# A change to a kernel

A Trainium2 kernel in raw Bass. Each change is traced through the code before it is run; then its result is given, and at the end why.

## The inputs

From the reference program:

~~~python
D_MODEL = 1024
BATCH = 1
SEQ = 1024
DEPTH = 2
GRID_W = 64
CTX_LEN = 256
CONV_WIDTH = 3
D_CONV = 512
N_DIFF_HEADS = 4
DIFF_QK_DIM = 64
DIFF_V_DIM = 128
D_ATTN = N_DIFF_HEADS * DIFF_V_DIM
N_FOURIER_GROUPS = 8
FOURIER_GROUP = D_MODEL // N_FOURIER_GROUPS
D_FF = 4 * D_MODEL
Q_BLOCK = 128
ROPE_BASE = 10000.0
LN_EPS = 1e-6
SUBLN_EPS = 1e-5
DEEPNORM_ALPHA = (2.0 * DEPTH) ** 0.25
DEEPNORM_BETA = (8.0 * DEPTH) ** -0.25
N_EVEN = (DEPTH + 1) // 2
N_ODD = DEPTH // 2
COL_CONV = 3 * D_CONV
COL_Q = N_DIFF_HEADS * 2 * DIFF_QK_DIM
COL_K = N_DIFF_HEADS * 2 * DIFF_QK_DIM
COL_V = D_ATTN
Q0 = COL_CONV
K0 = Q0 + COL_Q
V0 = K0 + COL_K
D_IN = V0 + COL_V
DEPTH_2 = 1
N_META = 16
D_MIX = D_MODEL
D_POOL = D_MIX // 4
POOL_WINDOWS = (2, 4, 8, 16)
POOL_GROUPS = len(POOL_WINDOWS)
POOL_GW = D_POOL // POOL_GROUPS
D_CONV_2 = D_MIX // 4
CONV_K = 31
D_RNN = D_MIX - D_POOL - D_CONV_2
RG_HEADS = 8
RG_HD = D_RNN // RG_HEADS
RG_CONV_K = 4
RG_C = 8.0
D_FF_2 = 4 * D_MODEL
def setup_inputs(seed=0):
    out = dict(first_inputs(seed))
    for name, value in second_inputs(seed + 1).items():
        if name != "x":
            out[name + "_2"] = value
    return out
def setup_inputs(seed=0):
    import zlib
    import numpy as np
    out = dict(_drawn_inputs(seed))
    spreads = {}
    factors = {'ctx': 4.651,
     'ada_b': 4.2,
     'lambda_qk': 8.0,
     'subln_g': 8.0,
     'convb_dw_b_2': 6.079,
     'convb_ln_g_2': 3.813,
     'convb_ln_b_2': 8.0,
     'rg_b_a_2': 31.682,
     'rg_b_x_2': 8.0,
     'pool_scale_2': 3.05}
    for name, (base, spread) in spreads.items():
        noise = np.random.default_rng([zlib.crc32(name.encode()), seed]).standard_normal(out[name].shape)
        drawn = base * np.exp(spread * noise) if base else spread * noise
        out[name] = __import__('jax').numpy.asarray(drawn.astype(out[name].dtype))
    for name, factor in factors.items():
        out[name] = (out[name] * factor).astype(out[name].dtype)
    return out
~~~

## The kernel

This version passes the check below. Parts that the changes do not touch are left out, as marked.

~~~python
import math
from contextlib import ExitStack
import numpy as np
import concourse.bass as bass
from concourse import mybir
P = 128
F32 = mybir.dt.float32
F32R = mybir.dt.float32r
ALU = mybir.AluOpType
ACT = mybir.ActivationFunctionType
AX_X = mybir.AxisListType.X
T = 1024
D = 1024
TT = T // P
KT = D // P
# ... lines 16 to 35 left out
UNIT = 1024
# ... lines 37 to 53 left out
    start, at, groups = {}, 0, []
# ... lines 55 to 64 left out
class Signal:
    def __init__(self, sem, step, of):
        self.sem, self.step, self.of = sem, step, of
        self.count, self.value = 0, {}
    def inc(self, *key):
        self.count += self.step
        if key and key in self.value and self.value[key] != self.count:
            raise ValueError(f"{self.sem} {key} is signalled twice or in another order")
        self.value[key] = self.count
        return self.sem, self.step
    def also(self, *key):
        self.value[key] = self.count
    def at(self, *key):
        if key not in self.value and not self.of.counting:
            raise KeyError(f"{self.sem} {key}")
        return self.sem, self.value.get(key, 0)
    def now(self):
        return self.sem, self.count
class Waits:
    def __init__(self, engine):
        self.engine, self.seen = engine, {}
    def wait_ge(self, sem, value):
        if value > self.seen.get(id(sem), 0):
            self.seen[id(sem)] = value
            self.engine.wait_ge(sem, value)
class Ring:
# ... lines 91 to 93 left out
    def clear(self):
        self.n, self.free = 0, [() for _ in range(self.size)]
# ... lines 96 to 99 left out
        for signal, of in self.free[slot]:
# ... lines 101 to 104 left out
    def of(self, *key):
        return self.where.get(key, 0)
# ... lines 107 to 111 left out
class Unit:
    def __init__(self, pieces, after=None, gate=None, zero=False, size=UNIT, ada=None, att=None,
                 two_phase=None):
        self.pieces, self.after, self.gate, self.zero = pieces, after, gate, zero
        self.size, self.ada, self.att, self.two_phase = size, ada, att, two_phase
        self.spot, self.before, self.left_by = None, [], ()
class Kernel:
# ... lines 119 to 136 left out
    def place(self, name, at, shape, dtype=F32):
        return self.nc.alloc_sbuf_tensor_at(name, shape, dtype, offset=self.base + at)
    def allocate(self):
        self.base = (self.nc.sbuf_base + 31) // 32 * 32
        self.col_at, self.col_groups, n_cols = vector_columns()
        at = 0
# ... lines 143 to 151 left out
        self.cc = sb("cc", [P, KT, 2])
# ... lines 153 to 164 left out
        self.temp_at = at
# ... lines 166 to 168 left out
        self.raw = [sb(f"raw{i}", [P, UNIT]) for i in range(N_RAW)]
        split_at = at
        self.split_slot = [sb(f"split{i}", [P, 2, UNIT], F32R) for i in range(N_SPLIT)]
# ... lines 172 to 174 left out
        h_at = at
# ... lines 176 to 181 left out
        self.row_b = sb("row_b", [P, D])
        KB = 1024
        place = self.place
        self.page = place("page", raw_at, [P, N_PAGE, 2, CH])
# ... lines 186 to 191 stand in the diff
        self.prob1 = [place(f"prob1{i}", h_at + (5 - i) * row, [P, KEYS]) for i in range(2)]
        self.PT = [place(f"PT{i}", h_at + (2 + i) * row, [P, KEYS // P, P]) for i in range(2)]
        self.prob0.append(place("prob02", u_at + 40 * KB, [P, KEYS]))
        self.KK = [place(f"KK{i}", split_at + i * 20 * KB, [P, 2, KEYS], F32R) for i in range(2)]
        self.V = [place(f"V{i}", split_at + (10 + 25 * i) * KB, [P, KEYS]) for i in range(2)]
        self.Q_hi = place("Q_hi", r_at, [P, 2, T], F32R)
        self.Q_lo = place("Q_lo", r_at + 8 * KB, [P, 2, T], F32R)
        self.O = [place(f"O{i}", u_at + (8 + 16 * i) * KB, [P, TPC, HEADS * P]) for i in range(NCH)]
        self.conv_gc = place("conv_gc", h_at, [P, T])
        self.gv = place("conv_gv", h_at + 4 * KB, [P, T + 2])
        self.cv = [place(f"conv_cv{i}", h_at + 8 * KB + 32 + i * 4 * KB, [P, T]) for i in range(2)]
        self.Uc_hi = place("Uc_hi", r_at, [P, KT, CTX], F32R)
        self.Uc_lo = place("Uc_lo", r_at + 8 * KB, [P, KT, CTX], F32R)
        self.rope_cos = place("rope_cos", r_at + 16 * KB, [P, T])
        self.rope_sin = place("rope_sin", r_at + 20 * KB, [P, T])
        self.stage = [place(f"stage{i}", r_at + 24 * KB + 2 * KB * i, [P, CH]) for i in range(4)]
        self.XHc = place("XHc", r_at, [P, CTT, D])
        self.ctx_raw = place("ctx_raw", r_at + 8 * KB, [P, CTT, D])
        self.ada_rows = place("ada_rows", r_at + 16 * KB, [P, 2, UNIT])
        self.conv_in = place("conv_in", r_at + 16 * KB, [P, 4, T])
        self.XHall = place("XHall", r_at, [P, TT, D])
        self.XF = place("XF", u_at + 32 * KB, [P, TT, D])
        fold = [P, KT, TPC, P]
        self.odd_fold = [place("odd_fold_hi", u_at, fold, F32R), place("odd_fold_lo", u_at + 16 * KB, fold, F32R)]
        self.odd_raw = place("odd_raw", u_at, fold)
        self.even_fold = place("even_fold", r_at, [P, 2, EVEN_TILES, D])
        temp_at = self.temp_at
        self.fold_temp = [place(f"fold_temp{i}", temp_at + 4 * KB * i, [P, D]) for i in range(2)]
        even = (4 * 2 * EVEN + 31) // 32 * 32
        self.odd_hi = place("odd_hi", u_at + 32 * KB, [P, KT, 2, CH // 2], F32R)
        self.odd_lo = place("odd_lo", u_at + 48 * KB, [P, KT, 2, CH // 2], F32R)
        self.even_hi = [place(f"even_hi{i}", temp_at + 2 * i * even, [P, 2, EVEN], F32R) for i in range(2)]
        self.even_lo = [place(f"even_lo{i}", temp_at + (2 * i + 1) * even, [P, 2, EVEN], F32R) for i in range(2)]
# ... lines 225 to 232 left out
        self.meta_hat = place("meta_hat", xc_at + 4 * KB, [META, D])
        assert xc_at + 24 * TM + 32 <= r_at + 44 * KB and self.base + at <= self.nc.sbuf_usable_end, (at, xc_at - r_at)
        half = [P, HALF_K, CH]
        self.pair_raw = [place(f"pair_raw{i}", r_at + (16 + 8 * i) * KB, [P, KT, 2, P]) for i in range(2)]
        self.stash = {(0, 0): place("stash00", r_at + 16 * KB, half), (0, 1): place("stash01", r_at + 24 * KB, half),
                      (1, 0): place("stash10", raw_at + 12 * KB, half), (1, 1): place("stash11", m_at, half)}
        self.row_sum = {"5": place("row_sum5", h_at, [P, 2, HALF_K, CH], F32R),
                        "6": place("row_sum6", h_at + 16 * KB, [P, 2, HALF_K, CH], F32R),
                        "3": place("row_sum3", r_at, [P, 2, HALF_K, CH], F32R)}
        self.even_raw = [place(f"even_raw{i}", u_at + 32 * i * KB, [P, 4, D]) for i in range(2)]
        self.last_weight = place("last_weight", u_at + 56 * KB, [P, 2, 2, CH], F32R)
        self.act_land = [place("act_land0", raw_at + 32 * KB, [P, 2, CH])] + [
            place(f"act_land{i}", u_at + (44 + 4 * i) * KB, [P, 2, CH]) for i in (1, 2)]
        self.tee = place("tee", u_at + 16 * KB, [P, SUPER, CH])
# ... lines 247 to 259 left out
        self.vec_turned, self.ada_summed, self.turned = s("vec_turned"), s("ada_summed"), s("turned")
        self.up_done, self.down_done = s("up_done"), s("down_done")
        self.gate_turned, self.pe_done, self.ada_taken = s("gate_turned"), s("pe_done"), s("ada_taken")
        self.cc_ok, self.rooted, self.hat_ok = s("cc_ok"), s("rooted"), s("hat_ok")
# ... lines 264 to 270 left out
        self.ada_x_ok, self.mod_ok, self.lo, self.gated_ok = s("ada_x_ok"), s("mod_ok"), s("lo"), s("gated_ok")
# ... lines 272 to 287 left out
        self.h_back = [d(f"h_back{i}") for i in range(TT)]
        self.pair_in = [d(f"pair_in{i}") for i in range(2)]
        self.act_in = [d(f"act_in{i}") for i in range(2)]
        self.act_land_in = [d(f"act_land_in{i}") for i in range(3)]
# ... lines 292 to 297 stand in the diff
        return self.cols[:, at:at + n]
    def bank(self, *key):
        return self.psum[:, self.banks.of(*key), :]
    def stored(self, *key):
        return self.store[self.stages.of(*key)].at(*key)
    def plan_units(self):
        a = self.a
        units = []
        def up(w, col):
            v = w[:, col:col + P].rearrange("(k p) m -> p k m", p=P)
# ... lines 308 to 314 stand in the diff
                units.append(Unit([(lambda r: r[:], a["ada_w"][layer, k * P:(k + 1) * P, part * UNIT:(part + 1) * UNIT])],
                                  ada=(layer, part, k)))
            del ada[:n]
        def mlp(name, w1, w2):
# ... lines 319 to 322 left out
        ada_units(2 * KT)
# ... lines 324 to 326 left out
        for i in range(4):
            up(w_in, K0 + i * P)
            ada_units(2)
        for i in range(4):
            v = w_in[2 * i * P:(2 * i + 2) * P, V0:V0 + 512].rearrange("(k p) n -> p k n", p=P)
            units.append(Unit([(lambda r: r[:].rearrange("p (k n) -> p k n", k=2), v)]))
# ... lines 333 to 339 stand in the diff
                    for e in range(2)]
        def queries(h):
            for half in range(2):
                units.append(Unit(twice(self.d_q, h, 0, half * CH, CH, 0) + twice(self.d_q, h, 1, half * CH, CH, CH),
# ... lines 344 to 361 left out
        for i in range(3):
            units.append(Unit([(lambda r: r[:], a["dft"][i])], size=CH if i == 1 else UNIT))
# ... lines 364 to 389 left out
        assert not ada
        order = {}
        for n, u in enumerate(units):
# ... lines 393 to 395 left out
            if u.ada:
# ... lines 397 to 404 left out
        self.first, at = {}, 0
# ... lines 406 to 414 left out
    def place_units(self):
# ... lines 416 to 420 left out
        left = [[] for _ in range(N_PAGE)]
        ring = 0
        for u in self.units:
# ... lines 424 to 435 left out
            if u.att and u.att[0] == "v":
                u.raw, u.left_by = self.V[u.att[1] % 2], self.values_left(u)
                continue
            if u.att or u.ada or u.s < mix:
# ... lines 440 to 452 left out
            u.raw = self.page[:, u.page].rearrange("p a n -> p (a n)")
# ... lines 454 to 457 left out
            if not u.ada and not u.att and u.s >= mix:
# ... lines 459 to 480 left out
    def place_mlp_unit(self, u, left):
# ... lines 482 to 484 left out
        u.raw = self.page[:, u.page].rearrange("p a n -> p (a n)")
# ... lines 486 to 489 left out
        u.before = left[hi] + (left[lo] if j else [])
# ... lines 491 to 497 left out
    def free_slot(self, s):
        signal, key = self.freed.get(s, (self.up_done, ()))
# ... lines 500 to 507 left out
    def wait_left(self, on, ends):
        for kind, *of in ends:
# ... lines 510 to 518 left out
            elif of[0].ada:
                on.wait_ge(*(self.ada_taken if of[0].ada[:2] in ((0, 1), (0, 0)) else self.ada_x_ok).at(*of[0].ada))
            else:
                on.wait_ge(*(self.att_lo.at("w", of[0].s) if of[0].att else self.low_done(of[0].s)))
def sync_program(k, sp):
    on = Waits(sp)
    a, at = k.a, 0
# ... lines 526 to 528 left out
    for u in k.units:
# ... lines 530 to 537 left out
        for dst, src in u.pieces:
            sp.dma_start(dst(u.raw), src).then_inc(*k.landing(u).inc())
# ... lines 540 to 546 left out
def act_hi(k, act, on, hi, src, *key):
    return act.copy(hi, src).then_inc(*k.hi.inc(*key))
def dve_lo(k, dve, on, lo, src, hi, *key):
    on.wait_ge(*k.hi.at(*key))
    return dve.tensor_tensor(lo, src, hi.bitcast(F32), ALU.subtract).then_inc(*k.lo.inc(*key))
def act_weights(k, act, on, s):
# ... lines 553 to 558 left out
    act_hi(k, act, on, u.hi[:, 0:n], u.raw[:, 0:n], "w", s)
def dve_weights(k, dve, on, s):
    u, n = k.split[s], k.split[s].size
    on.wait_ge(*k.landed(u))
    if u.gate:
        on.wait_ge(*k.gate_ok.at(*u.gate))
        dve.tensor_tensor(u.raw, u.raw, k.row_gate[:], ALU.mult).then_inc(*k.gated_ok.inc(s))
        k.gated_ok.also("gate", *u.gate)
    k.wait_left(on, u.before)
# ... lines 568 to 586 stand in the diff
        if (layer, part) in SUM_BEFORE:
            on.wait_ge(*k.ada_summed.at(*SUM_BEFORE[layer, part]))
        dve.tensor_scalar(acc, u.raw, c, None, ALU.mult).then_inc(*k.ada_x_ok.inc(layer, part, i))
# ... lines 590 to 599 stand in the diff
    for i in range(KT):
        m = pe.matmul(k.psum[:, b, i:i + 1], acc[:, i * P:(i + 1) * P], k.ones[:, 0:1], start=True, stop=True)
    m.then_inc(*k.ada_summed.inc(layer, part))
def dve_mod(k, dve, on, layer, part, conds=1):
    on.wait_ge(*k.ada_summed.at(layer, part))
    on.wait_ge(*k.cols_ok.at(1))
    ps = k.bank("ada", layer, part)[:, 0:conds * KT].rearrange("p (i a) -> p a i", a=conds)
    bias = k.columns("ada_b", 48 * layer + KT * part, KT)
    one = 1.0 if part in (1, 4) else 0.0
    for cond, mod in enumerate((k.mod[:, layer], k.mod_ctx)[:conds]):
        m = dve.scalar_tensor_tensor(mod[:, KT * part:KT * part + KT], ps[:, cond], one, bias,
                                     ALU.add, ALU.add)
    m.then_inc(*k.mod_ok.inc(layer, part))
def pe_gate_row(k, pe, on, layer, which, slots=(None, None)):
# ... lines 614 to 651 left out
def dve_measure(k, dve, on, src, rows, width, rms, *key):
    n = k.smalls.take(on, key)
    s = k.small[:, n, :]
    parts = (width + CH - 1) // CH
    for i in range(parts):
        m = dve.bn_stats(s[0:rows, 6 * i:6 * i + 6], src[:, i * CH:min(width, (i + 1) * CH)])
    m.then_inc(*k.step.inc())
    on.wait_ge(*k.step.now())
    m = dve.bn_aggr(s[0:rows, 12:14], s[0:rows, 0:6 * parts])
    if rms:
        m.then_inc(*k.step.inc())
        on.wait_ge(*k.step.now())
        m = dve.tensor_scalar(s[0:rows, 13:14], s[0:rows, 12:13], s[0:rows, 12:13], s[0:rows, 13:14], ALU.mult, ALU.add)
# ... lines 665 to 681 left out
def pe_start(k, pe, on):
# ... lines 683 to 688 left out
    for n, part in enumerate((1, 0)):
        banks = [k.banks.take(on, ("ada row", part, half), (k.ada_row_ok, (part, half))) for half in range(2)]
        for i in range(KT):
            u = k.units[n * KT + i]
            on.wait_ge(*k.landed(u))
            for half in range(2):
                m = pe.matmul(k.psum[0:2, banks[half], :], k.cc[:, i, :], u.raw[:, half * CH:(half + 1) * CH],
# ... lines 696 to 703 left out
def pe_turn_first(k, pe, on, groups):
    pe_turn_chunk(k, pe, on, "project", 0, [k.XH[0][:, t, :] for t in range(TPC)],
                  lambda t: on.wait_ge(*k.hat_ok.at("x", t)), groups)
def pe_turn_ada_rows(k, pe, on, part):
    b = k.banks.take(on, ("ada", 0, part), (k.mod_ok, (0, part)))
# ... lines 709 to 711 left out
    m.then_inc(*k.ada_summed.inc(0, part))
# ... lines 713 to 723 left out
def act_start(k, act, on):
    x = k.a["x"][0].rearrange("(t p) d -> p t d", p=P)
    ctx = k.a["ctx"][0].rearrange("(t p) d -> p t d", p=P)
    def load(t):
        if t < TT + CTT:
            dst, _, landed = token_tile(k, t)
            act.dma_start(dst, x[:, t, :] if t < TT else ctx[:, t - TT, :]).then_inc(*landed.inc("in"))
    def hat(t):
        src, dst, _ = token_tile(k, t)
# ... lines 733 to 735 left out
        act.activation(dst, src, ACT.Identity, bias=bias, scale=scale).then_inc(*k.hat_ok.inc("x", t))
# ... lines 737 to 741 left out
    act.activation(k.cc[:, :, 0], k.columns("c", 0, 8), ACT.Silu)
    act.activation(k.cc[:, :, 1], k.columns("c_ctx", 0, 8), ACT.Silu).then_inc(*k.cc_ok.inc())
# ... lines 744 to 749 left out
def dve_start(k, dve, on):
# ... lines 751 to 754 left out
    at = 0
# ... lines 756 to 765 left out
    dve.tensor_reduce(k.lam[:, 0:2], pairs, AX_X, ALU.add).then_inc(*k.lam_ok.inc("sums"))
# ... lines 767 to 769 left out
    dve.tensor_scalar(k.lam[:, 4:5], k.lam[:, 4:5], -LAM_INIT, None, ALU.add).then_inc(*k.lam_ok.inc())
    def hat(t):
        src, _, landed = token_tile(k, t)
        on.wait_ge(*landed.at("in"))
        dve_measure(k, dve, on, src, P, D, False, "x", t)
        dve_scale(k, dve, on, P, False, "x", t)
    def mod(part):
        on.wait_ge(*k.ada_taken.at(0, part, KT - 1))
        for half in range(2):
            dve.tensor_copy(k.ada_rows[0:2, part, half * CH:(half + 1) * CH],
                            k.bank("ada row", part, half)[0:2, :]).then_inc(*k.ada_row_ok.inc(part, half))
# ... lines 781 to 784 left out
    dve_mod(k, dve, on, 0, 1, 2)
    mod(0)
    dve_mod(k, dve, on, 0, 0, 2)
    for s in range(2):
        dve_weights(k, dve, on, s)
def pe_turn_chunk(k, pe, on, stage, c, src, ready, groups=range(KT), slots=(None,)):
    for i in groups:
        b = k.banks.take(on, ("turn", stage, c, i), (k.taken, ("turn", stage, c, i)), slot=slots[i % len(slots)])
        for t in range(TPC):
            ready(c * TPC + t)
            m = pe.transpose(k.psum[:, b, t * P:(t + 1) * P], src[t][:, i * P:(i + 1) * P], k.ident[:])
# ... lines 796 to 810 left out
def dve_turn_chunk(k, dve, on, stage, c, between=None):
# ... lines 812 to 849 left out
def pe_turn_context(k, pe, on):
    for t in range(CTT):
        on.wait_ge(*k.hat_ok.at("x", TT + t))
# ... lines 853 to 865 left out
def pe_project(k, pe, on):
    ready = lambda t: on.wait_ge(*k.hat_ok.at("x", t))
# ... lines 868 to 878 left out
    for h in range(HEADS):
# ... lines 880 to 890 left out
        if h == HEADS - 1:
            pe_ada_sum(k, pe, on, 0, 2)
    V = [k.unit("v", i) for i in range(4)]
    for t in range(TT + CTT):
# ... lines 895 to 905 left out
        if t in ADA_SUM_AFTER_V:
            pe_ada_sum(k, pe, on, *ADA_SUM_AFTER_V[t])
    for u in V:
        k.freed[u.s] = k.up_done, ("v", TT + CTT - 1)
    for i in range(4):
        for part in range(3):
            m = 3 * i + part
            if m == CONV_LAST:
                continue
            u = k.unit("conv", m)
            for c in range(NCH):
# ... lines 917 to 924 stand in the diff
    nothing = lambda: None
    def context():
        on.wait_ge(*k.turned.at("ctx", KT // 2 - 1))
        for j in range(KT):
# ... lines 929 to 963 left out
    for t in range(TT):
        on.wait_ge(*k.hat_ok.at("x", t))
    for i in range(4):
        for part in range(3):
# ... lines 968 to 977 left out
            for key in ATT_IN_PROJECT.get(m, ()):
                act_att_unit(k, act, on, k.att[key])
def dve_project(k, dve, on):
    swap = [(i + 16) % 32 for i in range(32)]
    sw, xcos = k.temp[3], k.temp[4]
    def rope(what, h, c):
# ... lines 984 to 994 left out
        dve.tensor_tensor(st[:], sw[:], xcos[:], ALU.add).then_inc(*k.dve_done.inc(what, h, c))
# ... lines 996 to 1006 left out
            if c == NCH - 1:
                dve_weights(k, dve, on, 5 + i)
    for h in range(HEADS):
# ... lines 1010 to 1015 stand in the diff
        on.wait_ge(*k.hat_ok.at("x", t))
    dve.memset(k.gv[:, 0:1], 0.0)
    dve.memset(k.gv[:, T + 1:T + 2], 0.0).then_inc(*k.step.inc())
    for i in range(4):
        cv = k.cv[i % 2]
        for part in range(3):
# ... lines 1022 to 1036 left out
            if part == 1:
# ... lines 1038 to 1040 left out
                dve.tensor_scalar(cv[:], k.gv[:, 0:T], w[0], None, ALU.mult).then_inc(*k.step.inc())
                for tap in (1, 2):
                    on.wait_ge(*k.step.now())
                    dve.scalar_tensor_tensor(cv[:], k.gv[:, tap:tap + T], w[tap], cv[:], ALU.mult, ALU.add).then_inc(
# ... lines 1045 to 1050 stand in the diff
    on.wait_ge(*k.ada_summed.at(0, 0))
    pool.dma_start(k.rope_cos[:], k.a["rope_cos"]).then_inc(*k.cos_in.inc())
    pool.dma_start(k.rope_sin[:], k.a["rope_sin"]).then_inc(*k.sin_in.inc())
    def store(dst, src, ready, *key):
        on.wait_ge(*ready.at(*key))
        pool.dma_start(dst, src).then_inc(*k.store[k.stages.of(*key)].inc(*key))
    for c in range(NCH):
        s = slice(c * CH, (c + 1) * CH)
        for i in range(HEADS):
            store(k.d_q[i, :, s], k.stage[k.stages.of("q", i, c)][:], k.dve_done, "q", i, c)
    for h in range(HEADS):
# ... lines 1062 to 1070 stand in the diff
            for c in range(NCH):
                key = ("conv", m // 3, c)
                on.wait_ge(*k.dve_done.at("conv", m, c))
                pool.dma_start(k.d_conv[m // 3, :, c * CH:(c + 1) * CH], k.stage[k.stages.of(*key)][:]).then_inc(
# ... lines 1075 to 1082 left out
def act_att_unit(k, act, on, u):
# ... lines 1084 to 1087 left out
    if what == "q":
        if h == 0:
            on.wait_ge(*k.up_done.at("v", TT + CTT - 1))
        last = act.copy(k.Q_hi[:, :, i * CH:(i + 1) * CH], u.raw[:].rearrange("p (c n) -> p c n", c=2))
    elif what == "k":
        last = act.copy(KK[:, i, 0:T], u.raw[:])
    else:
        last = act.copy(KK[:, :, T:KEYS], u.raw[:, 0:2 * CTX].rearrange("p (c n) -> p c n", c=2))
    last.then_inc(*k.hi.inc("w", u.s))
def low_att_unit(k, engine, on, u):
# ... lines 1098 to 1102 left out
    if what == "q":
        for n in range(4):
            c, s = n // 2, slice(i * CH + n % 2 * (CH // 2), i * CH + (n % 2 + 1) * (CH // 2))
            last = engine.tensor_tensor(k.Q_lo[:, c, s], u.raw[:, n * (CH // 2):(n + 1) * (CH // 2)],
# ... lines 1107 to 1110 left out
    elif what == "k":
        for n in range(4):
            s = slice(n * (T // 4), (n + 1) * (T // 4))
            last = engine.tensor_tensor(KK[low, i, s], u.raw[low, s], KK[low, i, s].bitcast(F32), ALU.subtract)
# ... lines 1115 to 1117 left out
    else:
        last = engine.tensor_tensor(KK[low, :, T:KEYS], u.raw[low, 0:2 * CTX].rearrange("p (c n) -> p c n", c=2),
# ... lines 1120 to 1125 left out
    for part, (first, n) in enumerate(SCORE_PARTS):
# ... lines 1127 to 1132 left out
    (first, n), b = T_PARTS[part], T_BANKS[part]
# ... lines 1134 to 1184 left out
def units_at_step(i):
# ... lines 1186 to 1190 left out
    return {1: [("k", h, 0)], 2: [("k", h, 1)], 3: [("x", h, 0)], 5: [("q", h, 0)]}.get(qt, [])
# ... lines 1192 to 1196 left out
def act_gated_weights(k, act, on, s):
# ... lines 1198 to 1200 left out
    act_hi(k, act, on, u.hi, u.raw, "w", s)
def pool_gated_weights(k, pool, on, s):
# ... lines 1203 to 1205 left out
    for n in range(4):
        s = slice(n * (UNIT // 4), (n + 1) * (UNIT // 4))
        m = pool.tensor_tensor(u.lo[:, s], u.raw[:, s], u.hi[:, s].bitcast(F32), ALU.subtract)
# ... lines 1209 to 1212 left out
def pool_gate_unit(k, pool, on, u):
    for n in range(4):
        s = slice(n * (UNIT // 4), (n + 1) * (UNIT // 4))
        m = pool.tensor_tensor(u.raw[:, s], u.raw[:, s], k.row_gate[:, s], ALU.mult)
# ... lines 1217 to 1220 left out
def act_attention(k, act, on):
# ... lines 1222 to 1228 left out
        first, n = T_PARTS[part]
# ... lines 1230 to 1244 left out
    for i in range(len(STEPS) + 4):
# ... lines 1246 to 1263 left out
        for n in WEIGHTS_AT_STEP.get(i, ()):
# ... lines 1265 to 1277 left out
def dve_attention(k, dve, on):
# ... lines 1279 to 1285 left out
    for i in range(len(STEPS) + 4):
# ... lines 1287 to 1299 left out
        if 0 <= i - 1 < len(STEPS):
# ... lines 1301 to 1305 left out
            dve.reciprocal(sm[:, 4:6], sm[:, 2:4]).then_inc(*k.scaled.inc("sum", i - 1))
            on.wait_ge(*k.scaled.at("sum", i - 1))
# ... lines 1308 to 1310 left out
            dve.scalar_tensor_tensor(p0[:], p1[:], sm[:, 6:7], p0[:], ALU.mult, ALU.add).then_inc(
# ... lines 1312 to 1318 left out
def pool_attention(k, pool, on):
    for i in range(len(STEPS) + 4):
# ... lines 1321 to 1343 left out
        for n in WEIGHTS_AT_STEP.get(i, ()):
# ... lines 1345 to 1348 left out
def pe_down_tile(k, pe, on, stage, tt, units, operands, ready, slots=(None, None)):
# ... lines 1350 to 1377 left out
def dve_down_tile(k, dve, on, stage, tt, alpha, ready):
    for half in range(2):
# ... lines 1380 to 1382 left out
        acc = k.bank("down", stage, tt, half)
        if alpha == 1.0:
            m = dve.tensor_tensor(h, h, acc, ALU.add)
        else:
            m = dve.scalar_tensor_tensor(h, h, alpha, acc, ALU.mult, ALU.add)
        m.then_inc(*k.h_added.inc(stage, tt, half))
HEADS_AT = (4, 6)
def pe_conv_tile(k, pe, on, tt, slots=(None, None)):
    pe_down_tile(k, pe, on, "mix0", tt, [k.unit("mix", j) for j in range(FB)], lambda j, tt: u_operands(k, 0, j, tt),
                 lambda j, tt: on.wait_ge(*k.lo.at("u", "conv", 1, 3)), slots)
def pe_mix_out(k, pe, on):
# ... lines 1394 to 1401 left out
    for tt in range(TT):
        if tt in HEADS_AT:
            for h in range(HEADS):
                heads(h + HEADS_AT.index(tt) * HEADS)
# ... lines 1406 to 1463 left out
FOLD_ORDER = (0, 1, 4, 5, 2, 6, 3, 7)
# ... lines 1465 to 1478 left out
    def place(self, k, tt):
        if self.fourier:
            return k.XF[:, tt, :]
        if self.from_u and tt < TPC:
            return k.XHall[:, tt, :]
        return k.XH[tt // TPC][:, tt % TPC, :]
# ... lines 1485 to 1548 left out
        pe_turn_chunk(k, pe, on, b.name, 0, [b.place(k, t) for t in range(TPC)], lambda t: on.wait_ge(*b.hat(k, t)),
                      groups)
# ... lines 1551 to 1557 left out
    pe_turn_chunk(k, pe, on, b.name, 1, [b.place(k, t) for t in range(TPC, TT)], lambda t: on.wait_ge(*b.hat(k, t)))
# ... lines 1559 to 1563 left out
        act.activation(b.place(k, t), b.h(k, t), ACT.Identity, bias=bias, scale=scale).then_inc(
            *k.hat_ok.inc(b.name, t))
# ... lines 1566 to 1647 left out
def dve_gain(k, dve, on, b, t):
# ... lines 1649 to 1655 left out
    dve.scalar_tensor_tensor(h, h, scale, k.row_b[:], ALU.mult, ALU.add).then_inc(*k.dve_gained.inc(b.name, t))
# ... lines 1657 to 1663 left out
    at = k.first["table"]
# ... lines 1665 to 1693 left out
    at = k.first["table"]
# ... lines 1695 to 1762 left out
def dve_boundary(k, dve, on, b, tt):
# ... lines 1764 to 1769 left out
    def hat(t):
        if b.held_back(t) and b.on_vector(t):
# ... lines 1772 to 1774 left out
            dve.tensor_scalar(b.place(k, t), b.h(k, t), s, bias, ALU.mult, ALU.add).then_inc(*k.dve_hat.inc(b.name, t))
# ... lines 1776 to 1818 left out
    layer, which = b.rows
    pool.dma_start(k.row_g[:], k.a["ln_g"][layer, which].partition_broadcast(P)).then_inc(*k.row_g_in.inc(b.name))
    pool.dma_start(k.row_b[:], k.a["ln_b"][layer, which].partition_broadcast(P)).then_inc(*k.row_b_in.inc(b.name))
def pool_boundary(k, pool, on, b):
    for t in filter(b.by_pool, range(TT)):
# ... lines 1824 to 1829 left out
        pool.tensor_tensor(h, h, k.row_b[:], ALU.add).then_inc(*k.pool_gained.inc(b.name, t))
# ... lines 1831 to 1835 left out
def pe_up_tile(k, pe, on, stage, u, i, c, before, slot=None):
# ... lines 1837 to 1875 left out
    at = PAIR_ORDER.index(n) - 1
# ... lines 1877 to 1880 left out
    before = result_before(what, n)
# ... lines 1882 to 1894 left out
    k.banks.take(on, (name, p, n), freed, slot=bank)
# ... lines 1896 to 1916 left out
TILES_OF = {"mlp0": FOLD_ORDER, "mlp1": tuple(range(TT)), "mlp2": tuple(range(TT))}
# ... lines 1918 to 1920 left out
def pe_down_product(k, pe, on, name, i, after=None):
    p = DOWN_ORDER[i]
    banks = CHAIN_BANKS if p in CHAIN else OTHER_BANKS
    first, last = p in ("1", "2", "7"), i == len(DOWN_ORDER) - 1
# ... lines 1925 to 1956 left out
def pe_two_phase(k, pe, on, name, before, after=None):
# ... lines 1958 to 1982 left out
def act_row_sum(k, act, on, name, p, before, part=None):
# ... lines 1984 to 1993 left out
    hi, src = up_rows(k, p, 0), row_sum_source(k, p)
    s = slice(0, HALF_K) if part is None else slice(2 * part, 2 * part + 2)
    act_hi(k, act, on, hi[:, s, :], src[:, s, :], "us", name, p, part)
def dve_row_sum(k, dve, on, name, p, part=None):
# ... lines 1998 to 2002 left out
def dve_row_sums(k, dve, on, name, before):
    v11, v12, v21, v22 = (k.stash[c, half] for c in range(NCH) for half in range(2))
    def between(i):
        if i >= HALF_K:
            kk = i - HALF_K
            on.wait_ge(*k.taken.at("turn", before.name, 1, i))
            dve.tensor_tensor(v21[:, kk, :], v21[:, kk, :], v22[:, kk, :], ALU.add).then_inc(
# ... lines 2010 to 2037 left out
def dve_weight_sums(k, dve, on, name, n, first=True, middle=True, last=True):
# ... lines 2039 to 2064 left out
def act_result(k, act, on, name, what, n):
    out = result(k, what, n)
    if what == "12":
        on.wait_ge(*k.up_done.at(name, "3", n))
        wait_result_slot(k, on, name, what, n)
        src = k.bank(name, "3", n)
    else:
        on.wait_ge(*k.folded.at(name, what, n))
        src = out
    act.activation(out, src, ACT.Relu).then_inc(*k.relu_done.inc(name, what, n))
# ... lines 2075 to 2081 left out
def dve_result(k, dve, on, name, what, n):
# ... lines 2083 to 2088 left out
    dve.tensor_tensor(c, a, b, ALU.add).then_inc(*k.folded.inc(name, what, n))
# ... lines 2090 to 2094 left out
def dve_result_sums(k, dve, on, name, n):
# ... lines 2096 to 2099 left out
    dve.tensor_tensor(s1, c11, c12, ALU.add).then_inc(*k.folded.inc(name, "S1", n))
# ... lines 2101 to 2108 left out
    first = SUPER * (g // (DOWN_STEPS // 2)) + 2 * (g % STEPS_OF)
# ... lines 2110 to 2162 left out
def dve_down_sums(k, dve, on, name, i, d):
    s = i // len(PRODUCTS)
    for p, e in DOWN_SUMS_AFTER.get((i % len(PRODUCTS), d), ()):
# ... lines 2166 to 2177 left out
        elif p == "6":
            if s:
                on.wait_ge(*k.lo.at("weight", name, STEPS_OF * DOWN_ORDER.index("4") + e))
# ... lines 2181 to 2184 left out
        else:
            wait_rows(k, on, name, "2", s, e)
            on.wait_ge(*k.lo.at("weight", name, step + STEPS_OF * DOWN_ORDER.index("6")))
# ... lines 2188 to 2229 left out
    at = STEPS_OF * (i - FIRST_DONE - 1) + d
# ... lines 2231 to 2237 left out
    at = STEPS_OF * (i - FIRST_DONE - 1) + d
# ... lines 2239 to 2246 left out
def act_two_phase(k, act, on, name, before, after=None):
# ... lines 2248 to 2263 left out
        if not (before.rows and (i, c) in UP_AHEAD):
# ... lines 2265 to 2338 left out
def act_final_square(k, act, on, name, tt, half=None):
# ... lines 2340 to 2363 left out
def dve_two_phase(k, dve, on, name, before, after=None):
    row = lambda p, *part: dve_row_sum(k, dve, on, name, p, *part)
    op = lambda p, n: n < PAIRS and dve_up_weight(k, dve, on, name, p, n)
    sums = lambda n, *parts: n < PAIRS and dve_weight_sums(k, dve, on, name, n, *parts)
# ... lines 2368 to 2459 left out
def pool_two_phase(k, pool, on, name, before):
# ... lines 2461 to 2463 left out
    def store(what, n):
        done = {"S1": "S1", "S2": "S2", "S4": "S4", "11": "S3"}.get(what)
# ... lines 2466 to 2485 left out
def sync_two_phase(k, sp, on, name, w1, w2):
    for n in range(PLAIN, PAIRS):
# ... lines 2488 to 2494 left out
        src = w1[:, 2 * n * P:2 * (n + 1) * P].rearrange("(k p) (h m) -> p k h m", p=P, h=2)
        sp.dma_start(k.pair_raw[n % 2][:], src).then_inc(*k.pair_in[n % 2].inc(name, n))
    rows = w2.rearrange("(s d n h p) m -> s d h p n m", s=2, d=STEPS_OF, n=2, h=2)
    def evens(s, d):
        if s:
            on.wait_ge(*k.lo.at("weight", name, STEPS_OF * DOWN_ORDER.index("5") + d))
# ... lines 2501 to 2504 left out
    def odds(s, d):
        if s:
            on.wait_ge(*k.lo.at("weight", name, STEPS_OF * DOWN_ORDER.index("2") + d))
# ... lines 2508 to 2517 left out
    def acts(g):
        p = DOWN_ORDER[g // STEPS_OF]
        what = {label: of for of, label in STORED_AS.items()}[p]
# ... lines 2521 to 2529 left out
        first = down_pairs(g)[0]
        sp.dma_start(down_act_raw(k, g), k.d_act[name][int(p) - 1, first:first + 2].rearrange(
            "n p t -> p n t")).then_inc(*down_act_in(k, g).inc(name, g))
    def back(*tiles):
        on.wait_ge(*k.up_done.at(name, "5", PAIRS - 1))
        for t in tiles:
            sp.dma_start(k.H[:, t, :], k.d_h[name][t]).then_inc(*k.h_back[t].inc(name))
# ... lines 2537 to 2543 left out
    acts(5)
    acts(6)
    odds(0, 2)
# ... lines 2547 to 2553 stand in the diff
        if i == 4:
            evens(1, d)
        elif i == 7:
# ... lines 2557 to 2569 left out
def folded_tile(k, t):
    return k.XF[:, FOLD_ORDER.index(t), :]
def dve_odd_fold(k, dve, on, t):
# ... lines 2573 to 2579 left out
    for tile in (t, t + ODD_TILES):
        on.wait_ge(*b.hat(k, FOLD_ORDER.index(tile)))
# ... lines 2582 to 2589 left out
def dve_fold_sum(k, dve, on, t):
    on.wait_ge(*k.dve_done.at("odd fold", t))
    dve.tensor_tensor(folded_tile(k, t), folded_tile(k, t), folded_tile(k, t + ODD_TILES), ALU.add).then_inc(
        *k.dve_done.inc("sum", t))
def pool_folds(k, pool, on):
    for t in range(2):
        on.wait_ge(*k.dve_done.at("odd fold", t))
        pool.tensor_tensor(folded_tile(k, t), folded_tile(k, t), folded_tile(k, t + ODD_TILES), ALU.add).then_inc(
            *k.pool_done.inc("sum", t))
def pe_fourier(k, pe, on):
    tables = [k.unit("table", i) for i in range(4)]
    banks = []
    for t in range(ODD_TILES):
# ... lines 2603 to 2606 left out
        at = t % 2 * CH
        for g in range(KT):
            if t == 0:
                banks.append(k.banks.take(on, ("odd", g), (k.lo, ("odd", g))))
            if last:
                pe.matmul(k.psum[:, banks[g], :], k.odd_raw[:, g, t, :], u.raw[:, at:at + CH], start=False,
# ... lines 2613 to 2618 left out
    def evens(g):
# ... lines 2620 to 2623 left out
        for col, which in ((0, 1), (256, 0)):
            for t in range(EVEN_TILES):
                at = col * 2 + t * 256
                m = pe.matmul(k.psum[:, b, col:col + 256], k.even_fold[:, which, t, g * P:(g + 1) * P],
                              u.raw[:, at:at + 256], start=t == 0, stop=t == EVEN_TILES - 1)
# ... lines 2629 to 2681 left out
def act_fourier(k, act, on):
# ... lines 2683 to 2691 left out
    def evens(g):
# ... lines 2693 to 2695 left out
        for n, (src, dst) in enumerate(even_parts(k, 0, g)):
            act.activation(dst, src, ACT.Copy, scale=k.mod[:, 1, 8 + g:9 + g]).then_inc(*k.hi.inc("even", g, n))
    def channels(g):
        on.wait_ge(*k.pe_done.at("y1", g))
        n = 0
        for half in range(2):
            for src, dst in y1_parts(k, 0, g, half):
                act_hi(k, act, on, dst, src, "u", "y1", g, n)
                n += 1
    at = k.first["fout"]
# ... lines 2706 to 2721 left out
def dve_fourier(k, dve, on):
# ... lines 2723 to 2725 left out
    on.wait_ge(*k.pool_done.at("sum", 1))
    on.wait_ge(*k.dve_done.at("sum", 3))
    on.wait_ge(*k.down_done.at("mlp0", "tiles"))
    for which, op in ((1, ALU.subtract), (0, ALU.add)):
# ... lines 2730 to 2744 left out
    def evens(g):
        scale = k.mod[:, 1, 8 + g:9 + g]
        on.wait_ge(*k.hi.at("even", g, 1))
        ends, first = k.bank("even", g)[:, 256::P], k.first_sum[:, g, :]
        e_hi, e_lo = k.even_hi[g % 2], k.even_lo[g % 2]
        dve.scalar_tensor_tensor(first, ends, scale, k.shift_sum[:, g, :], ALU.mult, ALU.add).then_inc(*k.step.inc())
        for n, (src, dst) in enumerate(even_parts(k, 1, g)):
            dve.scalar_tensor_tensor(dst, src, scale, even_parts(k, 0, g)[n][1].bitcast(F32), ALU.mult, ALU.subtract)
# ... lines 2753 to 2757 left out
    def channels(g):
        n = 0
        for half in range(2):
            on.wait_ge(*k.hi.at("u", "y1", g, (1, 4)[half]))
            for (src, hi), (_, lo) in zip(y1_parts(k, 0, g, half), y1_parts(k, 1, g, half)):
                dve_lo(k, dve, on, lo, src, hi, "u", "y1", g, n)
                n += 1
    at = k.first["fout"]
# ... lines 2766 to 2776 left out
    for half in range(2):
        if half:
            ready = lambda tt: on.wait_ge(*k.h_added.at("fout0", tt, 1))
        else:
            ready = lambda tt: on.wait_ge(*BOUNDARY[1].hat(k, FOLD_ORDER.index(tt)))
# ... lines 2782 to 2789 left out
def pool_fourier(k, pool, on):
    pool_folds(k, pool, on)
    on.wait_ge(*k.pool_gained.at("post1", TT - 2))
    on.wait_ge(*k.dve_gained.at("post1", TT - 1))
# ... lines 2794 to 2801 stand in the diff
    pool_two_phase(k, pool, on, "mlp0", BOUNDARY[0])
    on.wait_ge(*k.lo.at("us", "mlp0", "7"))
    on.wait_ge(*k.dve_gained.at("post0", TT - 1))
# ... lines 2805 to 2827 left out
def taps(m):
    first = sum(n for of, n in TAPS_BEHIND.items() if of < m)
    return TAP_ORDER[first:first + TAPS_BEHIND.get(m, 0)]
# ... lines 2831 to 2868 left out
def pe_turn_back(k, pe, on):
    for pair in range(TPC):
        c = pair // 2
        if pair % 2 == 0:
            back = [k.banks.take(on, ("back", c, j), (k.taken, ("z", c, j))) for j in range(2)]
        on.wait_ge(*k.taken.at("dw", pair))
        v = dw_temp(k, pair)
        for i in range(2):
            for j in range(2):
                at = (2 * (pair % 2) + i) * P
                last = pe.transpose(k.psum[:, back[j], at:at + P], v[:, (2 * i + j) * P:(2 * i + j + 1) * P], k.ident[:])
        last.then_inc(*k.pe_done.inc("back", pair))
# ... lines 2881 to 2902 left out
def pe_mixers(k, pe, on):
    b = BOUNDARY[3]
    owed = None
    for m, c in IN2_ORDER:
        if (m, c) == (3, 0):
            pe_boundary_rest(k, pe, on, b)
        if (m, c) == (0, 1):
            on.wait_ge(*k.hat_ok.at("meta"))
# ... lines 2911 to 2955 left out
        for c, at, size in RG_PARTS:
# ... lines 2957 to 2977 left out
def act_mixers(k, act, on):
    b = BOUNDARY[3]
    at = k.first["in2"]
# ... lines 2981 to 2985 left out
    act.activation(k.meta_hat[:], k.meta_raw[:], ACT.Identity, bias=bias, scale=scale).then_inc(*k.hat_ok.inc("meta"))
    def normed_taps():
        for pair in range(TPC):
            if pair >= 2:
                k.act_temp.take(on, ("dw", pair), (k.pe_done, ("back", pair)))
# ... lines 2991 to 2999 left out
    for m, c in IN2_ORDER:
# ... lines 3001 to 3041 left out
        if m == 12:
            for c in range(NCH):
                for j in range(2):
                    on.wait_ge(*k.pe_done.at("back", 2 * c + 1))
                    act.activation(k.dw[j][:, c * CH:(c + 1) * CH], k.bank("back", c, j), ACT.Silu,
# ... lines 3047 to 3074 left out
        for c, at, size in RG_PARTS:
# ... lines 3076 to 3100 left out
    at = k.first["out2"]
# ... lines 3102 to 3118 left out
def dve_mixers(k, dve, on):
    b = BOUNDARY[3]
    at = k.first["in2"]
# ... lines 3122 to 3126 left out
    def softplus():
        lam = k.columns("rg_lambda_2", 0, 4)
        on.wait_ge(*k.act_done.at("softplus"))
        chain(dve.tensor_scalar(sp[2], sp[1], 2.0, None, ALU.add))
# ... lines 3131 to 3142 left out
    def pooling(i):
        x_t = pooled_of(k, i)
        s_a, s_b = k.gated
        for of in in2_parts(POOLED + i):
# ... lines 3147 to 3152 left out
        if i == 0:
            chain(dve.tensor_tensor(s_b[64:P, 3:TM], s_a[64:P, 3:TM], s_a[64:P, 1:TM - 2], ALU.add))
            parts = ((0, s_a, 2), (64, s_b, 4))
        else:
# ... lines 3157 to 3159 left out
            parts = ((0, s_a, 8), (64, s_b, 16))
        for p0, src, w in parts:
# ... lines 3162 to 3167 left out
    for m, c in IN2_ORDER:
        if (m, c) == (IN2 - 1, 1):
            dve_small_rows(k, dve, on, 0)
        if (m, c) == (0, 1):
# ... lines 3172 to 3178 left out
            dve.tensor_tensor(k.both_ident[:], k.ident[r, 0:META], k.ident[r, META:2 * META], ALU.add).then_inc(
# ... lines 3180 to 3213 left out
        for tap, g in taps(m):
            src, dst, w = k.gated[g], k.dw[g], k.columns("convb_dw_w_2", 2 * tap + g)
            if tap == 0:
                for of in (0, 1, -1):
                    on.wait_ge(*k.dve_done.at("in2", 2 + g, of))
                dve.tensor_scalar(dst[:, 0:T], src[:, 0:T], w, k.columns("convb_dw_b_2", g), ALU.mult,
                                  ALU.add).then_inc(*k.dve_done.inc("tap", 0, g))
                continue
            on.wait_ge(*k.dve_done.at("tap", tap - 1, g))
            dve.scalar_tensor_tensor(dst[:, 0:T], src[:, tap:tap + T], w, dst[:, 0:T], ALU.mult, ALU.add).then_inc(
                *k.dve_done.inc("tap", tap, g))
        dve_weights(k, dve, on, at + 5 + m)
        for raw_of, u in ((at + 11, k.unit("small")), (at + 12, k.unit("rg"))):
            if at + 5 + m == raw_of:
                on.wait_ge(*k.lo.at("w", raw_of))
                dve.memset(u.raw[:], 0.0).then_inc(*k.zeroed.inc(u.n))
# ... lines 3230 to 3260 left out
def dve_rg(k, dve, on, what, j):
# ... lines 3262 to 3264 left out
        for c, at, size in RG_PARTS:
# ... lines 3266 to 3271 left out
    elif what == "root":
        on.wait_ge(*k.act_done.at("a", j))
        dve.scalar_tensor_tensor(w_r, w_r, 1.0, w_t, ALU.add, ALU.mult).then_inc(*k.dve_done.inc("root", j))
    elif what == "scan":
# ... lines 3276 to 3279 left out
        dve.tensor_tensor_scan(w_r, w_a, xc[:], 0.0, ALU.mult, ALU.add).then_inc(*k.step.inc())
# ... lines 3281 to 3290 left out
    at = k.first["out2"]
# ... lines 3292 to 3352 left out
    on = Waits(pe)
# ... lines 3354 to 3364 left out
    on = Waits(act)
# ... lines 3366 to 3376 left out
    on = Waits(dve)
# ... lines 3378 to 3388 left out
    on = Waits(pool)
# ... lines 3390 to 3462 left out
~~~

## The check

Each version is built for the chip and then run in the instruction-level simulator with its race detector on. The run must end, and the outputs must be finite and agree with the reference within bounds. A version can fail by a data race, a semaphore race, a deadlock, NaN or inf, wrong values, a read of memory that it has not written, or a refusal by the build. The simulator fills memory that was never written with NaN and refuses most reads of bytes that still belong to an earlier tile.

## Change 1, to the kernel above

~~~diff
--- before.py
+++ after.py
@@ -186,6 +186,8 @@
         self.page_r = place("page_r", raw_at, [P, N_PAGE, 2, CH], F32R)
         self.act_page_r = place("act_page_r", r_at, [P, 2 * FB, 2, CH], F32R)
         self.ada_land = place("ada_land", self.temp_at + 6 * KB, [P, UNIT])
+        self.ada_first = place("ada_first", self.temp_at, [P, UNIT])
+        self.ada_pad = [place(f"ada_pad{i}", h_at + 16 * KB + 256 + 4 * KB * i, [P, UNIT]) for i in range(ADA_PADS)]
         self.XH = [place("XH0", u_at + 16 * KB, [P, TPC, D]), place("XH1", u_at + 48 * KB, [P, TPC, D])]
         row = 4 * KEYS
         self.prob0 = [place(f"prob0{i}", h_at + i * row, [P, KEYS]) for i in range(2)]
@@ -292,6 +294,7 @@
         self.even_in = [d(f"even_in{i}") for i in range(STEPS_OF)]
         self.odd_in = [d(f"odd_in{i}") for i in range(STEPS_OF)]
         self.row_g_in, self.row_b_in, self.meta_in = d("row_g_in"), d("row_b_in"), d("meta_in")
+        self.ada_in = [d(f"ada_in{i}") for i in range(ADA_PADS)]
         self.gelu_out, self.gelu_back = [d(f"gelu_out{i}") for i in range(3)], [d(f"gelu_back{i}") for i in range(4)]
     def columns(self, name, i=0, n=1):
         at = self.col_at[name] + i
@@ -308,7 +311,7 @@
             units.append(Unit([(lambda r: r[:].rearrange("p (k m) -> p k m", k=KT), v)]))
         def down(w, row, gate=None):
             units.append(Unit([(lambda r: r[:], w[row:row + P, :])], gate=gate))
-        ada = [(layer, part, k) for layer, parts in ((0, (1, 0, 2, 3, 4, 5)), (1, range(6))) for part in parts
+        ada = [(0, part, k) for part in (1, 0, 2, 3, 4, 5)
                for k in range(KT)]
         def ada_units(n):
             for layer, part, k in ada[:n]:
@@ -333,7 +336,7 @@
         for i in range(4):
             for part in (1, 2, 0):
                 up(w_in, part * D_CONV + i * P)
-                ada_units(ADA_BESIDE_CONV[3 * i + (1, 2, 0).index(part)])
+                ada_units(2)
         both = lambda what, h: [(what, h, c) for c in range(NCH)]
         def twice(dram, h, c, first, n, at):
             return [(lambda r, e=e: r[64 * e:64 * e + 64, at:at + n], dram[h, 64 * c:64 * c + 64, first:first + n])
@@ -568,19 +571,26 @@
     dve_lo(k, dve, on, u.lo[:, 0:n], u.raw[:, 0:n], u.hi[:, 0:n], "w", s)
     for v in k.beside.get(s, ()):
         dve_ada(k, dve, on, v)
-ADA_BESIDE_CONV = (24, 6, 5, 4, 5, 4, 4, 4, 4, 4, 4, 4)
-ADA_SUM_AFTER_V = {3: (0, 3), 6: (0, 4), 9: (0, 5)}
-ADA_SUM_AFTER_CONV = {1: (1, 0), 2: (1, 1), 3: (1, 2), 5: (1, 3), 6: (1, 4), 10: (1, 5)}
-MOD_AT = 5
-MOD_BEFORE = {(0, 3): (0, 2), (0, 4): (0, 3), (0, 5): (0, 4), (1, 0): (0, 5), (1, 1): (1, 0), (1, 2): (1, 1), (1, 3): (1, 2),
-              (1, 4): (1, 3), (1, 5): (1, 4)}
-SUM_BEFORE = {(0, 4): (0, 2), (0, 5): (0, 3), (1, 0): (0, 4), (1, 1): (0, 5), (1, 2): (1, 0), (1, 3): (1, 1), (1, 4): (1, 2),
-              (1, 5): (1, 3)}
-def ada_acc(k, part):
+    for e in late_of(s):
+        dve_late_ada(k, dve, on, e)
+ADA_PADS = 3
+ADA_LATE = 6 * KT
+LATE_BESIDE = {12: 26, **{n: 2 for n in range(13, 24)}}
+LATE_BEFORE_CONV = 34
+ADA_SUM_AFTER_V = {4: (1, 0), 7: (1, 1), 9: (1, 2)}
+ADA_SUM_AFTER_CONV = {2: ((0, 3), (1, 3)), 6: ((0, 4), (1, 4)), 10: ((0, 5), (1, 5))}
+MOD_AFTER_CONV = {2: ((0, 3),), 6: ((0, 4), (1, 4))}
+SUM_BEFORE = {(0, 4): (0, 2), (0, 5): (0, 3)}
+def late_of(s):
+    first = sum(n for of, n in LATE_BESIDE.items() if of < s)
+    return range(first, first + LATE_BESIDE.get(s, 0))
+def ada_acc(k, layer, part):
+    if layer:
+        return (k.ada_land, k.ada_first)[part % 2][:]
     return (k.row_g, k.row_b)[part % 2][:]
 def dve_ada(k, dve, on, u):
     layer, part, i = u.ada
-    acc, c = ada_acc(k, part), k.cc[:, i, 0:1]
+    acc, c = ada_acc(k, layer, part), k.cc[:, i, 0:1]
     on.wait_ge(*k.landed(u))
     if i == 0:
         on.wait_ge(*k.cc_ok.at())
@@ -590,10 +600,28 @@
     else:
         on.wait_ge(*k.ada_x_ok.at(layer, part, i - 1))
         dve.scalar_tensor_tensor(acc, u.raw, c, acc, ALU.mult, ALU.add).then_inc(*k.ada_x_ok.inc(layer, part, i))
-    if i == MOD_AT and (layer, part) in MOD_BEFORE:
-        dve_mod(k, dve, on, *MOD_BEFORE[layer, part])
+def dve_late_ada(k, dve, on, e):
+    part, i = divmod(e, KT)
+    acc, c, raw = ada_acc(k, 1, part), k.cc[:, i, 0:1], k.ada_pad[e % ADA_PADS][:]
+    if i == 0 and part >= 2:
+        dve_mod(k, dve, on, 1, part - 2)
+    on.wait_ge(*k.ada_in[e % ADA_PADS].at(e))
+    if i == 0:
+        dve.tensor_scalar(acc, raw, c, None, ALU.mult).then_inc(*k.ada_x_ok.inc(1, part, i))
+    else:
+        on.wait_ge(*k.ada_x_ok.at(1, part, i - 1))
+        dve.scalar_tensor_tensor(acc, raw, c, acc, ALU.mult, ALU.add).then_inc(*k.ada_x_ok.inc(1, part, i))
+def pool_late_ada(k, pool, on, e):
+    part, i = divmod(e, KT)
+    if e < ADA_PADS:
+        for t in range(TT):
+            on.wait_ge(*k.hat_ok.at("x", t))
+    else:
+        on.wait_ge(*k.ada_x_ok.at(1, *divmod(e - ADA_PADS, KT)))
+    src = k.a["ada_w"][1, i * P:(i + 1) * P, part * UNIT:(part + 1) * UNIT]
+    pool.dma_start(k.ada_pad[e % ADA_PADS][:], src).then_inc(*k.ada_in[e % ADA_PADS].inc(e))
 def pe_ada_sum(k, pe, on, layer, part):
-    acc = ada_acc(k, part)
+    acc = ada_acc(k, layer, part)
     on.wait_ge(*k.ada_x_ok.at(layer, part, KT - 1))
     on.wait_ge(*k.consts_ok.at())
     b = k.banks.take(on, ("ada", layer, part), (k.mod_ok, (layer, part)))
@@ -917,8 +945,8 @@
                 freed = (k.dve_done, ("conv", m, c)) if part else (k.taken, ("conv", m, c))
                 pe_up(k, pe, on, "project", u, ("conv", m), c, freed)
             k.freed[u.s] = k.up_done, ("project", ("conv", m), NCH - 1)
-            if m in ADA_SUM_AFTER_CONV:
-                pe_ada_sum(k, pe, on, *ADA_SUM_AFTER_CONV[m])
+            for of in ADA_SUM_AFTER_CONV.get(m, ()):
+                pe_ada_sum(k, pe, on, *of)
 def act_project(k, act, on):
     on.wait_ge(*k.mod_ok.at(0, 0))
     scale, shift = (lambda i: k.mod[:, 0, 8 + i:9 + i]), (lambda i: k.mod[:, 0, i:i + 1])
@@ -1010,6 +1038,7 @@
         for c in range(NCH):
             rope("k", h, c)
         dve_weights(k, dve, on, 9 + h)
+    dve_mod(k, dve, on, 0, 2)
     for s in range(13, 17):
         dve_weights(k, dve, on, s)
     for t in range(TT):
@@ -1045,6 +1074,9 @@
                         *k.step.inc())
             if m < 7:
                 dve_weights(k, dve, on, k.first["conv"] + 5 + m)
+            for of in MOD_AFTER_CONV.get(m, ()):
+                dve_mod(k, dve, on, *of)
+    dve_mod(k, dve, on, 0, 5)
     dve_mod(k, dve, on, 1, 5)
     dve_gate_row(k, dve, on, 0, 0)
 def pool_project(k, pool, on):
@@ -1062,9 +1094,21 @@
         for c in range(NCH):
             store(k.d_k[h, :, c * CH:(c + 1) * CH], k.stage[k.stages.of("k", h, c)][:], k.dve_done, "k", h, c)
         store(k.d_kc[h], k.stage[k.stages.of("kc", h)][:, 0:CTX], k.taken, "kc", h)
+    e = ADA_PADS
+    for first in range(e):
+        pool_late_ada(k, pool, on, first)
     for t in range(TT + CTT):
         store(k.d_v[t * P:(t + 1) * P, :], k.stage[k.stages.of("v", t)][:], k.taken, "v", t)
+        for _ in range(min(3, LATE_BEFORE_CONV - e)):
+            pool_late_ada(k, pool, on, e)
+            e += 1
+    while e < LATE_BEFORE_CONV:
+        pool_late_ada(k, pool, on, e)
+        e += 1
     for m in range(12):
+        for _ in range(min(2, ADA_LATE - e)):
+            pool_late_ada(k, pool, on, e)
+            e += 1
         for key in ATT_IN_PROJECT.get(m, ()):
             low_att_unit(k, pool, on, k.att[key])
         if m % 3 == 2 and m < CONV_LAST:
@@ -2547,7 +2591,7 @@
     odds(0, 3)
     for g, t in ((7, 4), (8, 6), (9, 0), (10, 2)):
         acts(g)
-        back(t, t + 1)
+        back(*TILES_OF[name][t:t + 2])
     for g in range(11, DOWN_STEPS):
         acts(g)
         i, d = g // STEPS_OF, g % STEPS_OF
@@ -2794,8 +2838,8 @@
     pool_rows(k, pool, BOUNDARY[2])
     pool_boundary(k, pool, on, BOUNDARY[2])
 def pool_mix_out(k, pool, on):
-    on.wait_ge(*k.ada_summed.at(1, 4))
-    on.wait_ge(*k.ada_summed.at(1, 5))
+    on.wait_ge(*k.ada_summed.at(0, 4))
+    on.wait_ge(*k.ada_summed.at(0, 5))
     pool_rows(k, pool, BOUNDARY[0])
     pool_boundary(k, pool, on, BOUNDARY[0])
 def pool_mlp0(k, pool, on):
~~~

### Trace

1. The hunks in order.
- `allocate`: adds `ada_first` at `temp_at`, 4 KiB, and three `ada_pad` of 4 KiB from `h_at` + 16 KiB + 256. All are overlays, so there is no growth.
- Semaphores: adds three DMA signals `ada_in`.
- `plan_units`: the unit list carries only layer 0, 48 ada units; each conv unit carries 2.
- Tables and `dve_ada`: layer 1 accumulates in `ada_land`/`ada_first`; adds `late_of`, `dve_late_ada` and `pool_late_ada`; removes the mod at i == 5.
- `pe_project`: several sums may follow one conv product.
- `dve_project`: `dve_mod(0, 2)` after the K loop, mods after conv 2 and 6, and `(0, 5)` at the end.
- `pool_project`: issues the late loads between stores.
- `sync_two_phase`: `back` follows `TILES_OF[name]`.
- `pool_mix_out`: waits for layer 0 sums 4 and 5.

2. Does the unit count still satisfy `assert not ada`? Before: 16 first, 4 × 2 beside K, and 24+6+5+4+5+6×4... in full 24+6+5+4+5+4+4+4+4+4+4+4 = 72, total 96, matching 2 × 6 × 8. After: 16 + 8 + 12 × 2 = 48 = 6 × 8. The assertion closes.

3. Late counts: `LATE_BESIDE` gives 26 at s=12 and 2 for each of s=13..23, 26 + 22 = 48 = `ADA_LATE`. s=13 takes e=26,27; s=15 takes 30,31; s=19 takes 38,39; s=23 takes 46,47. Pool issues 3 first, then `min(3, 34 - e)` per V tile: e=3,4,5 at t=0, 3t+3..3t+5 at t, reaching 34 at t=10. Then 2 per conv m: 34..47 over m=0..6. Every e is loaded once.

4. Do the pads collide with projection data? `conv_gc` ends at h_at + 4 KiB, `gv` at 8 KiB + 8, and the second `cv` at 16 KiB + 32. The pads start at 16 KiB + 256 and end at 28 KiB + 256. The x tiles are apparently in this area earlier; Pool waits for all `hat_ok` ("x", t) before the first three loads. Reuse waits for `ada_x_ok` of e-3, which is the reader of that pad. In attention, PT and prob1 cover the same bytes, but PE passes `pe_ada_sum(1, 5)` after conv 10, which needs all 48 late products, before it makes scores. This closes.

5. Do the accumulators collide? `ada_land` is at temp_at + 6 KiB. Rope's `sw` and `xcos` are `temp[3]` and `temp[4]`; whatever their size, DVE finishes the last K rope before `dve_weights(12)`, which starts e=0. Other users of `temp[0]` and `temp[1]` at that point are in omitted lines. Reuse by part + 2 is guarded: at i == 0, `dve_mod(1, part - 2)` waits for `ada_summed(1, part - 2)` before the overwrite. Layer 0 uses `SUM_BEFORE` for parts 4 and 5.

6. DVE order around the K loop. The last trip is `rope("k", 3, 0)`, `rope("k", 3, 1)`, `dve_weights(12)`. Inside that, after the split of 12 and the two beside adas, `for e in late_of(s)` runs e=0..25. At e=16 (part 2, i=0) DVE runs `dve_mod(1, 0)`; at e=24 (part 3, i=0) it runs `dve_mod(1, 1)`. Only after all 26 comes the added `dve_mod(k, dve, on, 0, 2)`.

7. What does PE need for these sums? After K head 3: `pe_ada_sum(0, 2)`. Then the V tiles; `ADA_SUM_AFTER_V = {4: (1, 0), 7: (1, 1), 9: (1, 2)}`. So `ada_summed(1, 0)` comes behind V4 and `ada_summed(1, 1)` behind V7. Are V's weights dependent on later DVE work? K loop splits reach s=9..12, and conv starts at s=12 (`k.first["conv"] + 5 + m` for m < 7 follows 13..16), so V is s=8..11, already split. Pool's own chain also advances: e=24,25,26 are issued at t=7 after waits for 21, 22, 23; before that the store of V7 is issued.

8. What about the PSUM banks? `pe_ada_sum` does `b = k.banks.take(on, ("ada", layer, part), (k.mod_ok, (layer, part)))`: the bank is free again only when `dve_mod` of that part has completed. There are 8 banks per partition (the Trainium skill, PSUM page). A V tile is 128 × 512 fp32, one bank. With the ring handing out slots in turn, the takes after the K products are: 0 (0,2), 1 V0, 2 V1, 3 V2, 4 V3, 5 V4, 6 (1,0), 7 V5, 8 V6. Take 8 falls on the slot of take 0. The body of `Ring.take` is omitted, but `self.n, self.free = 0, [() for _ in range(self.size)]` and `for signal, of in self.free[slot]` show a counter with the previous tenant's free condition per slot. A smaller ring would only bring the reuse earlier.

9. Follow it: V6 on PE waits for `mod_ok` at (0, 2). DVE increments it only after e=25. DVE is held before e=24 by `on.wait_ge(*k.ada_summed.at(1, 1))` in `dve_mod(1, 1)`. PE increments that after V7, which is behind V6. That is PE → mod(0,2) → DVE e=24 → ada_summed(1,1) → PE. The value confirms it: `mod_ok` is incremented in the order (0,1), (0,0), (1,0), (1,1), (0,2), so (0,2) is value 5 and V6 waits for 5, while only 3 increments can have occurred.

10. Could an earlier mod free it? In the removed code `MOD_BEFORE[(0, 3)] = (0, 2)` ran that mod at i == 5 of part 3 inside the s=12 block, needing only a sum PE had already issued. The change removes it, and part 2 of layer 0 now appears nowhere but after the loop. Nothing else increments it.

11. Remaining places. The mods after conv: (0,3) needs the sum after PE's conv 2; (1,3) is done at e=40, s=20, m=3, behind that same sum; (0,4),(1,4) after 6; (0,5),(1,5) need the sums after 10. Their accumulations end at s=15, 19 and 23, before those sums. Each of the 12 mods occurs once.

12. `back`: for mlp0 the slices are (2,6), (3,7), (0,1), (4,5); all eight tiles once, each on its own `h_back[t]`. For other stages the slices equal t, t+1. `pool_mix_out` waits for the last readers of `row_g` and `row_b`, now layer 0 parts 4 and 5. Both close.

13. Weighing: the only fault found is the cycle of steps 8 and 9. It depends on no timing, since PE and DVE each wait in program order. An unseen link is the round-robin choice in `take`, which the printed fields support. A possible unseen temp overlap is not established and ranks below. The forecast is that PE stops at about V6 with DVE at e=24, and the run hangs.

Verdict before the run: it deadlocks (chance of passing: 13 in 100).

### Result

The version deadlocked.

~~~text
DeadlockException: Deadlock detected!
simulate(): machine quiescent with 40 timeline(s) still parked — deadlock:
  core 0 I-1059: parked on SemWait { wait: SyncWait { sync_type: semaphore, id: 127, ant_name: Some("mod_ok"), wait_mode: sem_ge_imm, wait_value: Some(5), wait_reg: None }, receive_overhead_ns: 29 }
  core 0 I-1076: parked on DeviceAcq
~~~

## Trying a fix

Steps 8 to 10 found this fault. `I-1059`, parked on `mod_ok` at `Some(5)`, fits V6 wanting the bank of (0, 2), whose mod is fifth, behind e=24. The message does not explain `DeviceAcq` of `I-1076`. The repair puts that mod ahead of `dve_weights(12)`, making it third.

~~~diff
--- before.py
+++ after.py
@@ -1038,6 +1038,7 @@
         for c in range(NCH):
             rope("k", h, c)
+        if h == HEADS - 1:
+            dve_mod(k, dve, on, 0, 2)
         dve_weights(k, dve, on, 9 + h)
-    dve_mod(k, dve, on, 0, 2)
     for s in range(13, 17):
         dve_weights(k, dve, on, s)
~~~

The mod needs only the sum that PE issues behind K head 3, before any V tile, so V6 finds its bank free. The mods of (1, 0), (1, 1) and (1, 2) then precede the next takes of their banks. The main risks are an unseen placement of the part 2 products after split 12, and an overlap of `ada_first` or `ada_land` with temporaries in left-out lines, which the hang may have hidden. Chance of passing: 77 in 100.

The patched version passed the check.

The run confirms that the early `mod_ok` for (0, 2) ends the hang and that neither risk in the forecast failed the check; the patched version was not run on a chip. It cures the fault and keeps the rest of the change. It gives up an overlap: DVE now waits for the sum before split 12, its two products and e = 0. "Steps 8 to 10 found this fault" is too broad, as step 9 misplaces DVE's stop. Bank reuse rests on the left-out `Ring.take`.

## Why change 1 failed

DVE is stopped before e = 24. Pool issues e = 18..20 after storing V5 and e = 21..23 only after storing V6. While PE holds V6 there is no such store, so e = 21 is never loaded and DVE likely parks there. The wait in `dve_mod(1, 1)` for a sum behind V7 would close a second cycle at e = 24. Moving the mod of (0, 2) ahead of both opens both, because V6 then waits for nothing behind them.

The rule comes from the code: each engine passes its waits in program order, so the mod that frees a bank must not stand behind work that needs the bank's next tenant. Before the change the long run of products beside split 12 was loaded by SP's unit list and not between Pool's V stores, and the mod came within it.

A chip would hang too, since these are real semaphore waits; that is not run.

The trace in hindsight. The forecast of a hang was right. Steps 8 and 10 decided it, and the passing run supports the bank reuse that step 8 took from the printed fields of the left-out `Ring.take`. Step 9's "DVE is held before e=24" and step 13's "DVE at e=24" are false: e = 21 is loaded only after V6's store, so DVE stops there. Step 7 followed Pool's chain to V7 and missed V6. Step 3's "reaching 34 at t=10" is false: t ends at 9 with e = 32 issued, and the while loop issues 33. Step 2's fragment "24+6+5+4+5+6×4" should end in 7×4; its 72 is right. Step 5 left the users of the temporaries open.

To carry over. When a change delays the instruction that frees a PSUM bank, count the takes until that bank's reuse and check that nothing ahead of the freeing instruction, DMA loads gated by stores included, needs a result from that take or later.
